# A change to a kernel

A Trainium2 kernel in Tile for eight cores. Each change is traced through the code before it is run; then its result is given, and at the end why.

## The inputs

From the reference program:

~~~python
D_MODEL = 1024
BATCH = 1
SEQ = 512
DEPTH = 2
N_GROUPS = 4
GROUP_WIDTH = D_MODEL // N_GROUPS
D_MIX = N_GROUPS * GROUP_WIDTH
HEAD_DIM = 64
N_HEADS_G = GROUP_WIDTH // HEAD_DIM
RWKV_LORA = 32
RWKV_DECAY_SCALE = math.exp(-0.5)
RWKV_LNX_EPS = 64e-5
RWKV_IN = 3 * GROUP_WIDTH + 2 * RWKV_LORA
RWKV_COLS = RWKV_IN + GROUP_WIDTH
BRANCH_COLS = 4 * GROUP_WIDTH
W_IN_COLS = RWKV_COLS + 3 * BRANCH_COLS
CONV_WIDTH = 3
MOBA_BLOCK = 256
MOBA_TOPK = 3
MOBA_QBLOCK = 128
RET_CHUNK = 128
REL_BUCKETS = 32
REL_MAX_DIST = 128
NORM_EPS = 1e-6
kernel_name = "hymba_style_rwkv7_conv_moba_retnet_hybrid"
_drawn_inputs = setup_float32
def setup_float32(seed: int = 0) -> dict:
    key = jax.random.key(0)
    ks = jax.random.split(key, 17)
    f32 = jnp.float32
    nrm = lambda k, shape: jax.random.normal(k, shape, f32)
    G, L = GROUP_WIDTH, RWKV_LORA
    return {
        "x": nrm(ks[0], (BATCH, SEQ, D_MODEL)),
        "norm_w": 1.0 + 0.02 * nrm(ks[1], (DEPTH, D_MODEL)),
        "w_in": nrm(ks[2], (DEPTH, D_MODEL, W_IN_COLS)) * D_MODEL ** -0.5,
        "w_out": nrm(ks[3], (DEPTH, D_MIX, D_MODEL)) * D_MIX ** -0.5,
        "rwkv_mu": jax.random.uniform(ks[4], (DEPTH, RWKV_IN), f32),
        "rwkv_w0": 0.5 * nrm(ks[5], (DEPTH, G)),
        "rwkv_w2": nrm(ks[6], (DEPTH, L, G)) * 0.5 * L ** -0.5,
        "rwkv_a0": 0.5 * nrm(ks[7], (DEPTH, G)),
        "rwkv_a2": nrm(ks[8], (DEPTH, L, G)) * 0.5 * L ** -0.5,
        "rwkv_k_k": 0.85 + 0.05 * nrm(ks[9], (DEPTH, G)),
        "rwkv_k_a": 1.0 + 0.05 * nrm(ks[10], (DEPTH, G)),
        "rwkv_r_k": 0.1 * nrm(ks[11], (DEPTH, N_HEADS_G, HEAD_DIM)),
        "rwkv_lnx_w": 1.0 + 0.02 * nrm(ks[12], (DEPTH, G)),
        "rwkv_lnx_b": 0.02 * nrm(ks[13], (DEPTH, G)),
        "conv_w": nrm(ks[14], (DEPTH, CONV_WIDTH, G)) * CONV_WIDTH ** -0.5,
        "rel_bias": 0.5 * nrm(ks[15], (REL_BUCKETS, N_HEADS_G)),
        "final_norm_w": 1.0 + 0.02 * nrm(ks[16], (D_MODEL,)),
    }
def setup_float32(seed=0):
    import zlib
    import numpy as np
    out = dict(_drawn_inputs(seed))
    spreads = {}
    factors = {'rwkv_k_k': 8.0,
     'rwkv_lnx_w': 6.953,
     'rwkv_lnx_b': 6.882,
     'final_norm_w': 8.165,
     'rel_bias': 3.522}
    for name, (base, spread) in spreads.items():
        noise = np.random.default_rng([zlib.crc32(name.encode()), seed]).standard_normal(out[name].shape)
        drawn = base * np.exp(spread * noise) if base else spread * noise
        out[name] = __import__('jax').numpy.asarray(drawn.astype(out[name].dtype))
    for name, factor in factors.items():
        out[name] = (out[name] * factor).astype(out[name].dtype)
    return out
def setup_inputs():
    return {k: jnp.asarray(v).astype(jnp.bfloat16) for k, v in setup_float32(0).items()}
~~~

## The kernel

This version passes the check below. Parts that the changes do not touch are left out, as marked.

~~~python
import math
import ml_dtypes
import numpy as np
import concourse.bass as bass
from concourse import mybir
bf = mybir.dt.bfloat16
f32 = mybir.dt.float32
ACT = mybir.ActivationFunctionType
OP = mybir.AluOpType
GROUPS = [list(range(8))]
T, D, L = 512, 1024, 2
C = 64
DECAY = math.exp(-0.5)
NEG = -1.0e30
NP_ = 14
(MU_R, MU_K, MU_V, MU_L, W0, A0, K_K, K_A, R_K, LNW, LNB, CW0, CW1, CW2) = range(NP_)
def input_shard_spec():
    hd = ("core_b", "hbm")
    return {
        "x": (None, ("core_a", "core_b", "hbm"), None),
        "rwkv_w0": (None, hd),
        "rwkv_w2": (None, None, hd),
# ... lines 23 to 32 left out
def _bucket(d):
    d = np.asarray(d)
    df = np.maximum(d, 1).astype(np.float32)
    large = 16 + (np.log(df / np.float32(16)) / np.float32(math.log(8.0)) * np.float32(16)).astype(np.int32)
    large = np.minimum(large, 31)
    return np.where(d < 16, d, large)
def _pack(parts, rows=128):
    offs, arrs, o = {}, [], 0
    for k, v in parts.items():
        offs[k] = (o, v.shape[1])
        arrs.append(v)
        o += v.shape[1]
    return offs, np.concatenate(arrs, 1).astype(ml_dtypes.bfloat16)
def _consts():
# ... lines 47 to 53 left out
    rw = {
# ... lines 55 to 58 left out
        "scanm": np.tile((np.arange(256) % 64 != 0).astype(np.float32), (128, 1)),
# ... lines 60 to 64 left out
    th = (1.0 / (10000.0 ** np.linspace(0.0, 1.0, 32, dtype=np.float32))).astype(np.float32)
# ... lines 66 to 68 left out
    at = {
        "flip": eye[::-1].copy(),
        "swp": swp,
        "cos": np.concatenate([np.ones((64, T)), cs], 0),
        "sin": np.concatenate([np.zeros((64, T)), sn], 0),
    }
# ... lines 75 to 82 left out
def _decay_tables():
    out = np.zeros((4, 128, T), np.float32)
    s = np.arange(128)[:, None]
    t = np.arange(T)[None, :]
    for h in range(4):
        lg = math.log(1.0 - 2.0 ** (-5.0 - h))
        out[h] = np.where(t >= s, np.exp(lg * np.maximum(t - s, 0)), 0.0)
    return out.reshape(512, T).astype(ml_dtypes.bfloat16)
def kernel(tc, ins, outs):
    nc = tc.nc
    V, S, G, PE = nc.vector, nc.scalar, nc.gpsimd, nc.tensor
    pid = nc.partition_id()
    (co, carr), (ro, rarr), (ao, aarr), oarr = _consts()
    NT = max(rarr.shape[1], aarr.shape[1])
# ... lines 97 to 110 left out
    SYNC = mybir.DependencyInfo(mybir.DependencyClass.Sync, mybir.DependencyReason.DATA)
    with contextlib.ExitStack() as es:
        pool = es.enter_context(tc.sbuf_pool(name="glob", bufs=1))
        dpool = es.enter_context(tc.tile_pool(name="dr", bufs=1, space=bass.MemoryType.DRAM))
        def sb(shape, dt, name):
            return pool.tile(shape, dt, name=name)
# ... lines 117 to 128 left out
        def load_nw(l, eng):
            src = ins["norm_w"][l] if l < 2 else ins["final_norm_w"]
            src = src[0:D]
            src = bass.AP(tensor=src.tensor, offset=src.offset, ap=[[512, 2], [0, 64], [1, 512]])
            return [eng.dma_start(out=nws[l][:], in_=src)]
# ... lines 134 to 136 left out
        K = {k: cst[:, o:o + n] for k, (o, n) in co.items()}
# ... lines 138 to 140 left out
        held = []
        def load_w(l, slots, eng, hold=False):
            wv = ins["w_in"][l].rearrange("(k p) c -> p k c", p=128)
            for q in slots:
                rwo = (0, None, 256, 1088, 512, 1344, 832, 1600, 1856)[q]
                ato = (2112, 3136, 2368, 3392, 2624, 3648, 2880, 3904, 2112)[q]
                if q == 1:
                    base = isat * (ato - 768) + isat * h64 + 768
                else:
                    base = h64 + isat * (ato - rwo) + rwo
                i = eng.dma_start(out=wts[l][:, :, q, :], in_=wv[:, :, bass.ds(base, 64)])
                if hold:
                    held.append(i)
        def load_wo(l):
            wov = ins["w_out"][l].rearrange("(a e c p) n -> e a p c n", a=2, e=2, c=4, p=64)
            for e in range(2):
                for a in range(2):
                    held.append(nc.sync.dma_start(out=wos[l][64 * e:64 * e + 64, 4 * a:4 * a + 4, :], in_=wov[e, a]))
# ... lines 159 to 173 left out
        def late_params():
            for p, v in ((LNW, "rwkv_lnx_w"), (LNB, "rwkv_lnx_b")):
                held.append(nc.gpsimd.dma_start(out=prow[:, p, :], in_=ins[v][:, :]))
            held.append(nc.gpsimd.dma_start(out=prow[:, R_K, :], in_=ins["rwkv_r_k"][:, 0, :]))
            held.append(nc.gpsimd.dma_start(out=prow[:, CW0:CW0 + 3, :], in_=ins["conv_w"][:, :, :]))
            held.append(V.tensor_copy(lw[64:128, :, :], lw[0:64, :, :]))
        dect = sb([128, 512], bf, "dect")
        bv = sb([1, 640], bf, "bv")
        bdram = dpool.tile([1, 640], bf, name="bdram")
# ... lines 183 to 187 left out
        cdg = [sb([128, 3, 128], bf, f"cdg{l}") for l in range(L)]
# ... lines 189 to 191 left out
        NOSYNC = mybir.DependencyInfo(mybir.DependencyClass.NoSync, mybir.DependencyReason.DATA)
        def prm_cols(psum, lo, hi):
            pps = psum([128, hi - lo, 2], bf)
            for i in range(lo, hi):
                for th in range(2):
                    PE.transpose(pps[64 * th:64 * th + 64, i - lo, :], prow[:, i, :], K["eye"][0:2, 0:2])
            V.tensor_copy(prm[:, lo:hi, :], pps[:])
        def params(psum):
            prm_cols(psum, 0, A0 + 1)
            V.tensor_scalar(omu[:], prm[:, 0:4, :], -1.0, 1.0, OP.mult, OP.add)
            V.tensor_scalar(hwa[:], prm[:, W0:A0 + 1, :], 0.5, None, OP.mult)
        def params2(psum):
            prm_cols(psum, A0 + 1, NP_)
            V.tensor_scalar(hka[:, 0, :], prm[:, K_A, :], 0.5, None, OP.mult)
            V.tensor_scalar(hka[:, 1, :], prm[:, K_A, :], -0.5, 1.0, OP.mult, OP.add)
        def warm(psum, n, rhs=None, after=None):
            if rhs is None:
                rhs = last_pl[0][:].rearrange("p b t -> p (b t)")
            wps_ = psum([128, math.prod(rhs.shape[1:])])
            for i in range(n):
                for d in range(2):
                    m = PE.matmul(wps_[64 * d:64 * d + 64, :], lhsT=K["eye"][:, 64 * d:64 * d + 64], rhs=rhs, start=True, stop=True)
                    if after is not None and i + d == 0:
                        tc.add_manual_dep(m.ins, after.ins.name, NOSYNC, reason="filler behind this")
        last_pl = [None]
        def bias_table(psum):
            for i, (a, b) in enumerate(((0, 512), (512, 640))):
                bps = psum([1, 512])
                PE.matmul(bps[:, 0:b - a], lhsT=rb[:], rhs=oneh[:, a:b], start=True, stop=True)
                S.copy(bv[:, a:b], bps[:, 0:b - a])
            nc.gpsimd.dma_start(out=bdram[:], in_=bv[:])
            bsrc = bdram[0:1, 0:512]
            bsrc = bass.AP(tensor=bsrc.tensor, offset=bsrc.offset, ap=[[1, 128], [1, 512]])
            return nc.gpsimd.dma_start(out=btab[:], in_=bsrc)
        hTs = [[sb([128, 8, 4, 64], bf, f"hT{l}{d}") for d in range(2)] for l in range(L)]
        ymine = sb([128, 512], bf, "ymine")
        yalls = [sb([128, 8, 64], bf, f"yall{l}") for l in range(L)]
        fin = [sb([128, 8, 256], bf, f"fin{d}") for d in range(2)]
# ... lines 230 to 234 left out
        QRI = sb([128, 4, 3, 64], bf, "QRI")
        ysq = sb([128, 4, 65], f32, "ysq")
        HPZ = sb([128, 4, 2, 64], f32, "HPZ")
# ... lines 238 to 241 left out
        def init_consts():
            V.memset(ysq[:, :, 64:65], 64e-5)
            V.memset(Pt[:, :, 0:1], 1.0)
            V.memset(halo[0:64, :], 0.0)
            V.memset(rsb[0:64, :], 1.0)
            V.memset(qsc[0:64, 0:1], 0.125)
            V.memset(qsc[64:128, 0:1], 1.0)
            V.memset(qsc[0:64, 1:2], 1.0)
            V.memset(qsc[64:128, 1:2], 0.125)
        def rstd(xh, name, psb, split=False):
            ss = [pool.tile([128, 1], f32, name=f"ss{name}{h}") for h in range(2)]
            nps = psb.tile([128, 1], f32, name="nps", tag="p0")
            for h in range(2):
                junk = pool.tile([128, 256], bf, name=f"junk{h}", tag=f"junk{h}")
                if split and h == 1:
                    V.scalar_tensor_tensor(junk[:], xh[h], 1.0, xh[h], OP.mult, OP.mult, accum_out=ss[h][:])
                else:
                    S.activation(junk[:], xh[h], ACT.Square, accum_out=ss[h][:])
                m = PE.matmul(nps[:], lhsT=pairt[:], rhs=ss[h][:], start=h == 0, stop=h == 1)
            warm(lambda sh: psb.tile(sh, f32, name='wm', tag='p2'), 5, K["eye"].unsqueeze(1).broadcast_to([128, 2, 128]), m)
            rst = pool.tile([128, 1], f32, name=f"rst{name}")
            ms = pool.tile([128, 1], f32, name=f"ms{name}")
            mi = V.tensor_scalar(ms[:], nps[:], 1e-6, None, OP.add)
            pw = G.tensor_tensor(rst[:], ms[:], mhalf[:, 0:1], OP.pow)
            return rst, mi, pw
        def boundary(xh, nw, name, psb, cc, sems, hT, split=False):
            xnw = [pool.tile([128, 256], bf, name=f"xnw{h}", tag=f"xnw{h}") for h in range(2)]
# ... lines 269 to 274 left out
            if not split:
                tc.add_manual_dep(x1.ins, mi.ins.name, NOSYNC, reason="the mean square goes first")
            rdg = pool.tile([128, 128], bf, name="rdg", tag="rdg")
            V.tensor_scalar(rdg[:], K["eye"], rst[:], None, OP.mult)
            tps = psb.tile([128, 4, 2, 64], f32, name="tps", tag="p1b")
# ... lines 280 to 282 left out
            for d in range(2):
                pl = pool.tile([128, 4, 64], bf, name=f"pl{d}{name}")
                c = (S.copy if d == 0 else V.tensor_copy)(pl[:], tps[:, :, d, :])
                pls.append((pl, c))
            for d in range(2):
                cc.remote_dma_broadcast_einops(
# ... lines 289 to 293 left out
            if not split:
                warm(lambda sh: psb.tile(sh, f32, name="wm", tag="p2"), 12, xs[:, 0:256], m2)
            return pls[1][1], pls[0][1], m2, pw
        def rwkv(l, open_exchange):
            hT = hTs[l]
            wt = wts[l]
            def hx(k, th):
                return hT[k // 4][:, 4 * th:4 * th + 4, k % 4, :]
            def P(i):
                return prm[:, i, l:l + 1]
            with contextlib.ExitStack() as e2:
                wp = e2.enter_context(tc.sbuf_pool(name=f"rw{l}", bufs=1))
                pp = e2.enter_context(tc.psum_pool(name=f"rp{l}", bufs=1))
                def w(name, shape=(128, 256), dt=bf):
                    return wp.tile(list(shape), dt, name=f"{name}_{l}")
                cnt = [0, 0]
                def ps(shape, dt=f32):
                    cnt[0] += 1
                    return pp.tile(shape, dt, name=f"ps{cnt[0]}_{l}", tag=f"b{cnt[0] % ring[0]}")
                ring = [6]
                def side(shape, dt=f32):
                    cnt[1] += 1
                    return pp.tile(shape, dt, name=f"sd{cnt[1]}_{l}", tag=f"s{cnt[1] % 2}")
                TH = (slice(0, 64), slice(64, 128))
                def proj(wfn, half, p):
                    for k in range(4 * half, 4 * half + 4):
                        for th in range(2):
                            PE.matmul(p[TH[th]], lhsT=wfn(k), rhs=hx(k, th), start=k == 0, stop=k == 7)
                def side_piece(q, k0, k1, p):
                    for k in range(k0, k1):
                        for th in range(2):
                            PE.matmul(p[TH[th]], lhsT=wt[:, k, q, :], rhs=hx(k, th), start=k == 0, stop=k == 7)
                def side_half(q, half, p):
                    proj(lambda k: wt[:, k, q, :], half, p)
                def mix(p, mi, out, eng=V):
                    t1 = wp.tile([128, 256], f32, name=f"mx{mi}_{l}")
                    S.activation(t1[:], p[:], ACT.Copy, scale=omu[:, mi, l:l + 1])
                    V.scalar_tensor_tensor(out[:, 1:256], p[:, 0:255], P(mi), t1[:, 1:256], OP.mult, OP.add)
                    V.tensor_copy(halo[64:128, mi:mi + 1], p[0:64, 255:256])
                    eng.tensor_scalar(out[:, 0:1], halo[:, mi:mi + 1], P(mi), t1[:, 0:1], OP.mult, OP.add)
                def v3(t):
                    return t[:].rearrange("p (c t) -> p c t", c=4)
                def dmm(out, lh, rh, start=True, stop=True, cs_=range(4)):
                    for c in cs_:
                        for th in range(2):
                            PE.matmul(out(TH[th], c), lhsT=lh(TH[th], c), rhs=rh(TH[th], c), start=start, stop=stop)
                mask4 = K["mask"].rearrange("p (a t) -> p a t", a=2).unsqueeze(1).broadcast_to([128, 4, 2, 64])
                maskl4 = K["maskl"].unsqueeze(1).broadcast_to([128, 4, 64])
                eye4 = K["eye64"].unsqueeze(1).broadcast_to([128, 4, 64])
                ey = K["eye"]
                if l == 0:
                    G.tensor_copy(QRI[:, :, 2, :], eye4)
                    G.memset(HPZ[:], 0.0)
                warm(ps, 13 if l == 0 else 12)
                man = tc.manual_schedule(engines={mybir.EngineType.PE, mybir.EngineType.Activation, mybir.EngineType.DVE, mybir.EngineType.Pool})
                man.__enter__()
                pk, lo, pr, pv = [ps([128, 256]) for _ in range(4)]
                for q, p in ((2, pk), (1, lo), (0, pr)):
                    side_half(q, 0, p)
                for q, p in ((2, pk), (1, lo), (0, pr)):
                    side_half(q, 1, p)
                side_half(4, 0, pv)
                if l == 0:
                    params(side)
                    params2(side)
                    warm(side, 4)
                lm, km, rm, vm = w("lm"), w("km"), w("rm"), w("vm")
                mix(pk, MU_K, km)
                mix(lo, MU_L, lm)
                pbc = side([128, 2, 256])
                pgh = side([128, 2, 256])
                pb, pc, pg, ph = pbc[:, 0], pbc[:, 1], pgh[:, 0], pgh[:, 1]
                side_half(3, 0, pb)
                sq = w("sq")
                S.activation(sq[:], km[:], ACT.Square, scale=P(K_K))
                nps = ps([128, 4])
                for c in range(4):
                    for th in range(2):
                        PE.matmul(nps[TH[th], c:c + 1], lhsT=sq[TH[th], 64 * c:64 * c + 64], rhs=K["blk"][TH[th], 64 * th:64 * th + 1], start=True, stop=True)
                ssb = w("ssb", (128, 4), f32)
                V.tensor_scalar(ssb[:], nps[:], 1e-24, None, OP.max)
                rin = w("rin", (128, 4))
                G.tensor_tensor(rin[:], ssb[:], mhalf[:], OP.pow)
                lt = w("lt")
                i = S.activation(lt[:], lm[:], ACT.Tanh)
                if l == 0:
                    late_loads(i)
# ... lines 381 to 383 left out
                for th in range(2):
                    PE.matmul(wps[TH[th], :], lhsT=lw[64 * th:64 * th + 32, l, :], rhs=lt[64 * th:64 * th + 32, :], start=True, stop=True,
                              tile_position=(64 * th, 64 * th))
                for th in range(2):
                    PE.matmul(aps[TH[th], :], lhsT=lw[64 * th + 32:64 * th + 64, l, :], rhs=lm[64 * th + 32:64 * th + 64, :], start=True, stop=True,
                              tile_position=(64 * th + 32, 64 * th))
                side_half(4, 1, pv)
                side_half(3, 1, pb)
                tw = w("tw", dt=f32)
                S.activation(tw[:], wps[:], ACT.Tanh, bias=hwa[:, 0, l:l + 1], scale=0.5)
                ta = w("ta")
                S.activation(ta[:], aps[:], ACT.Tanh, bias=hwa[:, 1, l:l + 1], scale=0.5)
                ff = w("ff")
                S.activation(ff[:], ta[:], ACT.Identity, bias=hka[:, 1, l:l + 1], scale=hka[:, 0, l:l + 1])
                sg = w("sg", dt=f32)
                V.tensor_scalar(sg[:], tw[:], 1.0, None, OP.add)
                cs = w("cs", dt=f32)
                V.tensor_tensor_scan(cs[:], K["scanm"], sg[:], 0.0, OP.mult, OP.add)
                cs3 = cs[:].rearrange("p (c t) -> p c t", c=4)
                rinv = ps([128, 256])
                for c in range(4):
                    for th in range(2):
                        PE.matmul(rinv[TH[th], 64 * c:64 * c + 64], lhsT=rin[TH[th], c:c + 1].broadcast_to([64, 64]), rhs=ey[TH[th], 64 * th:64 * th + 64], start=True, stop=True)
                kp = w("kp")
                G.tensor_tensor(kp[:], km[:], ff[:], OP.mult)
                pinv = w("pinv", (128, 4, 64), f32)
                S.activation(pinv[:], cs3, ACT.Exp, scale=0.5 * DECAY)
                S.activation(Pt[:, :, 1:65], cs3, ACT.Exp, scale=-0.5 * DECAY)
                side_half(5, 0, pc)
                side_half(5, 1, pc)
                side_half(6, 0, pg)
                side_half(6, 1, pg)
                kkn = w("kkn")
                V.scalar_tensor_tensor(kkn[:], km[:], P(K_K), rinv[:], OP.mult, OP.mult)
                abk = w("abk")
                V.scalar_tensor_tensor(abk[:], ta[:], 1.0, kkn[:], OP.add, OP.mult)
                nB = w("nB", (128, 4, 64))
                V.scalar_tensor_tensor(nB[:], v3(abk), -0.5, pinv[:], OP.mult, OP.mult)
                V.tensor_tensor(QRI[:, :, 0, :], v3(kkn), Pt[:, :, 0:64], OP.mult)
                Kt = w("Kt", (128, 4, 64))
                G.tensor_tensor(Kt[:], v3(kp), pinv[:], OP.mult)
                G.tensor_tensor(QRI[:, :, 1, :], v3(rm), Pt[:, :, 1:65], OP.mult)
                v1, v2 = w("v1", dt=f32), w("v2", (128, 257), f32)
                G.memset(v2[0:64, 0:1], 0.0)
                S.activation(v2[:, 1:257], pv[:], ACT.Copy, scale=P(MU_V))
                S.activation(v1[:], pv[:], ACT.Copy, scale=omu[:, MU_V, l:l + 1])
                G.tensor_copy(v2[64:128, 0:1], v2[0:64, 256:257])
                G.tensor_tensor(vm[:], v1[:], v2[:, 0:256], OP.add)
                pbs, tcg, pcs, c3 = w("pbs"), w("tcg"), w("pcs"), w("c3")
                tg = w("tg")
                cc_ = w("cc", (128, 258))
                cu = w("cu", (128, 258))
                n1p, ntp = ps([128, 4, 64]), ps([128, 4, 64])
                dmm(lambda s, c: n1p[s, c], lambda s, c: QRI[s, c, 0, :], lambda s, c: nB[s, c])
                dmm(lambda s, c: ntp[s, c], lambda s, c: nB[s, c], lambda s, c: QRI[s, c, 0, :])
                N1, NT = w("N1", (128, 4, 64)), w("NT", (128, 4, 64))
                V.tensor_tensor(N1[:], n1p[:], maskl4, OP.mult)
                V.tensor_tensor(NT[:], ntp[:], mask4[:, :, 0, :], OP.mult)
                S.copy(pbs[:], pb)
                S.copy(cc_[:, 2:258], pc)
                side_half(7, 0, ph)
                Ktok = w("Ktok", (128, 4, 64))
                MB = w("MB", (128, 4, 2, 64))
                def tok_major(dst, src):
                    t_ = ps([128, 4, 64], bf)
                    for c in range(4):
                        for th in range(2):
                            PE.transpose(t_[TH[th], c, :], src[TH[th], c, :], ey[TH[th], 64 * th:64 * th + 64])
                    S.copy(dst, t_[:])
                def arb():
                    ab_ = ps([128, 4, 64])
                    dmm(lambda s, c: ab_[s, c], lambda s, c: nB[s, c], lambda s, c: QRI[s, c, 1, :])
                    V.tensor_tensor(MB[:, :, 0, :], ab_[:], mask4[:, :, 1, :], OP.mult)
                X0 = w("X0", (128, 4, 2, 64))
                xprev = [X0[:, 0:2]]
                xa = lambda s, c: X0[s, c]
                def square(lev, Pn, PT_):
                    q1 = ps([128, 4, 64])
                    dmm(lambda s, c: q1[s, c], lambda s, c: Pn[s, c, :], lambda s, c: PT_[s, c, :])
                    P1 = w(f"P1{lev}", (128, 4, 64))
                    V.tensor_copy(P1[:], q1[:])
                    P0 = None
                    if lev < 4:
                        q0 = ps([128, 4, 64])
                        dmm(lambda s, c: q0[s, c], lambda s, c: PT_[s, c, :], lambda s, c: Pn[s, c, :])
                        P0 = w(f"P0{lev}", (128, 4, 64))
                        S.copy(P0[:], q0[:])
                    return P0, P1
                def apply(lev, xacc, PT_):
                    xpa, xpb = ps([128, 2, 2, 64]), ps([128, 2, 2, 64])
                    na, nb = w(f"Xa{lev}", (128, 2, 2, 64)), w(f"Xb{lev}", (128, 2, 2, 64))
                    for c in range(4):
                        for th in range(2):
                            s = TH[th]
                            o = (xpa, xpb)[c // 2][s, c % 2]
                            PE.matmul(o, lhsT=PT_[s, c, :], rhs=xacc(s, c), start=True, stop=c < 2)
                            if c >= 2:
                                PE.matmul(o, lhsT=ey[s, 64 * th:64 * th + 64], rhs=xacc(s, c), start=False, stop=True)
                    V.tensor_tensor(na[:], xpa[:], xprev[0], OP.add)
                    S.copy(nb[:], xpb[:])
                    xprev[0] = na[:]
                    return lambda s, c: (na, nb)[c // 2][s, c % 2]
                Pn, PT_ = N1, NT
                Pq = square(0, Pn, PT_)
                MK = w("MK", (128, 4, 2, 64))
                kps = ps([128, 4, 2, 64])
                dmm(lambda s, c: kps[s, c], lambda s, c: Kt[s, c], lambda s, c: QRI[s, c, 0:2, :])
                V.tensor_tensor(MK[:, :, 0, :], kps[:, :, 0, :], mask4[:, :, 0, :], OP.mult)
                tq = ps([128, 4, 64], bf)
                for c in range(4):
                    for th in range(2):
                        PE.transpose(tq[TH[th], c, :], QRI[TH[th], c, 0, :], ey[TH[th], 64 * th:64 * th + 64])
                S.copy(X0[:, :, 0, :], tq[:])
                Vt = w("Vt", (128, 4, 64))
                tv = ps([128, 4, 64])
                vm3 = v3(vm)
                for c in range(4):
                    for th in range(2):
                        PE.matmul(tv[TH[th], c, :], lhsT=vm3[TH[th], c, :], rhs=K["vcen"][TH[th], :], start=True, stop=True)
                S.copy(Vt[:], tv[:])
                Pq1 = square(1, *Pq)
                av = ps([128, 4, 64])
                dmm(lambda s, c: av[s, c], lambda s, c: MK[s, c, 0, :], lambda s, c: Vt[s, c, :])
                S.copy(X0[:, :, 1, :], av[:])
                side_piece(7, 4, 8, ph)
                rk, gs = w("rk"), w("gs")
                gl, bg, bon = w("gl"), w("bg"), w("bon")
                G.tensor_tensor(rk[:], rm[:], kp[:], OP.mult)
                V.tensor_tensor(MK[:, :, 1, :], kps[:, :, 1, :], mask4[:, :, 1, :], OP.mult)
                for lev in range(5):
                    nxt = Pq1 if lev == 0 else square(lev + 1, *Pq) if lev < 4 else None
                    xa = apply(lev, xa, PT_)
                    PT_ = Pq[1]
                    Pq = nxt
                    if lev == 0:
                        tok_major(Ktok[:], Kt)
                        G.tensor_scalar(rblk[l][:], K["blk"], P(R_K), None, OP.mult)
                        for j in range(3):
                            G.tensor_scalar(cdg[l][:, j, :], K["eye"], P(CW0 + j), None, OP.mult)
                    if lev == 1:
                        tok_major(MB[:, :, 1, :], nB)
                        arb()
                    if lev == 2:
                        S.activation(tg[:], pg, ACT.Tanh, scale=0.5)
                        V.tensor_tensor(cu[:, 2:258], ph, cc_[:, 2:258], OP.mult)
                        G.memset(cu[0:64, 0:2], 0.0)
                        G.tensor_copy(cu[64:128, 0:2], cu[0:64, 256:258])
                    if lev == 3:
                        V.scalar_tensor_tensor(gs[:], tg[:], 1.0, pg, OP.add, OP.mult)
                        G.tensor_scalar(gl[:], gs[:], P(LNW), 0.5, OP.mult, OP.mult)
                    if lev == 4 and l == 0:
                        open_exchange()
                    if lev == 1:
                        pcg_ = side([128, 2, 256])
                        pcg, bo = pcg_[:, 0], pcg_[:, 1]
                    if lev >= 1:
                        side_piece(8, 2 * lev - 2, 2 * lev, pcg)
                    if lev == 4:
                        S.activation(tcg[:], pcg, ACT.Tanh, scale=0.5)
                        V.scalar_tensor_tensor(pcs[:], tcg[:], 1.0, pcg, OP.add, OP.mult)
                xa = apply(5, xa, PT_)
                def ZW(s, c, a):
                    return xa(s, c)[:, a, :]
                gfa, gfb = ps([128, 2, 2, 64]), ps([128, 2, 2, 64])
                FGa = w("FGa", (128, 2, 2, 64))
                FGb = w("FGb", (128, 2, 2, 64))
                SG = w("SG", (128, 4, 2, 64))
                def gfmm(c):
                    for th in range(2):
                        s = TH[th]
                        o = (gfa, gfb)[c // 2][s, c % 2]
                        PE.matmul(o, lhsT=ZW(s, c, 0), rhs=MB[s, c, :, :], start=True, stop=c < 2)
                        if c >= 2:
                            PE.matmul(o, lhsT=ey[s, 64 * th:64 * th + 64], rhs=QRI[s, c, 1:3, :], start=False, stop=True)
                gfmm(0)
                gfmm(1)
                hp = ps([128, 4, 64])
                for c in range(4):
                    for th in range(2):
                        s = TH[th]
                        PE.matmul(hp[s, c], lhsT=Ktok[s, c, :], rhs=Vt[s, c, :], start=True, stop=False)
                        PE.matmul(hp[s, c], lhsT=MB[s, c, 1, :], rhs=ZW(s, c, 1), start=False, stop=True)
                gfmm(2)
                gfmm(3)
                V.tensor_tensor(FGa[:], gfa[:], QRI[:, 0:2, 1:3, :], OP.add)
                V.tensor_tensor(HPZ[:, :, 0, :], hp[:], Pt[:, :, 64:65].broadcast_to([128, 4, 64]), OP.mult)
                S.copy(FGb[:], gfb[:])
                def FG(s, c, a):
                    return (FGa, FGb)[c // 2][s, c % 2, a, :]
                g0 = ps([128, 64])
                for th in range(2):
                    PE.matmul(g0[TH[th], :], lhsT=FG(TH[th], 0, 1), rhs=ey[TH[th], 64 * th:64 * th + 64], start=True, stop=True)
                S.activation(SG[:, 1, 1, :], g0[:], ACT.Copy, scale=Pt[:, 0, 64:65])
                V.tensor_copy(SG[:, 1, 0, :], HPZ[:, 0, 0, :])
                PE.matmul(bo, lhsT=rblk[l][:], rhs=rk[:], start=True, stop=True)
                cvp = side([128, 256])
                for j in range(3):
                    PE.matmul(cvp[:], lhsT=cdg[l][:, j, :], rhs=cu[:, j:j + 256], start=j == 0, stop=j == 2)
                yT = pp.tile([128, 4, 64], f32, name=f"yT_{l}", tag="b4")
                yp = pp.tile([128, 4, 64], f32, name=f"yp_{l}", tag="b5")
                ring[0] = 4
                def yterm(n, th, c):
                    s = TH[th]
                    first = c == 0 and n == 0
                    last = n == (1 if th == 0 and c == 0 else 2)
                    a, b = ((lambda: (MK[s, c, 1, :], Vt[s, c, :])), (lambda: (MB[s, c, 0, :], ZW(s, c, 1))), (lambda: (FG(s, c, 0), Sx(th, c))))[n]()
                    PE.matmul(yp[s, c], lhsT=a, rhs=b, start=first, stop=last, skip_group_check=True)
                    PE.matmul(yT[s, c], lhsT=b, rhs=a, start=first, stop=last, skip_group_check=True)
                H1 = TH[1]
                S1 = w("S1", (128, 4, 64))
                def Sx(th, c):
                    return SG[TH[0], c, 0, :] if th == 0 else S1[TH[1], c, :]
                for j in (1, 2):
                    sp = ps([128, 2, 64])
                    for th in range(2):
                        PE.matmul(sp[TH[th]], lhsT=FG(TH[th], j, 1), rhs=SG[TH[th], j], start=True, stop=True)
                    V.scalar_tensor_tensor(SG[:, j + 1], sp[:], Pt[:, j, 64:65], HPZ[:, j], OP.mult, OP.add)
                    if j == 1:
                        V.scalar_tensor_tensor(c3[:], cvp[:], 0.5, pbs[:], OP.mult, OP.mult)
                    if j == 2:
                        V.tensor_tensor(bon[:], bo, vm[:], OP.mult)
                        G.tensor_scalar(bon[:], bon[:], P(LNB), 0.5, OP.add, OP.mult)
                        G.tensor_tensor(bg[:], bon[:], gs[:], OP.mult)
                    if j == 1:
                        for th in range(2):
                            G.tensor_tensor(ymine[64:128, 256 * th:256 * th + 256], c3[TH[th], :], pcs[TH[th], :], OP.mult)
                    for c in range(4):
                        for th in range(2):
                            yterm(j - 1, th, c)
                    warm(ps, 2, Vt[:].rearrange("p c t -> p (c t)"))
                sp = ps([128, 64])
                PE.matmul(sp[0:64], lhsT=FG(TH[0], 3, 1), rhs=SG[TH[0], 3, 0, :], start=True, stop=True)
                V.scalar_tensor_tensor(S1[64:128, 0, :], sp[0:64, :], Pt[0:64, 3, 64:65], HPZ[0:64, 3, 0, :], OP.mult, OP.add)
                gt = ps([128, 3, 64], bf)
                for j in range(3):
                    PE.transpose(gt[H1, j, :], SG[H1, j + 1, 1, :], ey[H1, 64:128])
                GT = w("GT", (128, 3, 64))
                S.copy(GT[H1], gt[H1])
                for c in range(1, 4):
                    yterm(2, 0, c)
                warm(ps, 2, Vt[:].rearrange("p c t -> p (c t)"))
                sa = ps([128, 3, 64])
                for j in range(3):
                    PE.matmul(sa[H1, j, :], lhsT=GT[H1, j, :], rhs=S1[H1, 0, :], start=True, stop=True)
                V.tensor_tensor(S1[H1, 1:4, :], sa[H1], SG[H1, 1:4, 0, :], OP.add)
                warm(ps, 2, SG[:, 2:4].rearrange("p c a t -> p (c a t)"))
                for c in range(4):
                    yterm(2, 1, c)
                S.activation(ysq[:, :, 0:64], yp[:], ACT.Square, scale=0.125)
                st = w("st", (128, 4), f32)
                V.tensor_reduce(st[:], ysq[:], mybir.AxisListType.X, OP.add)
                yr = w("yr", (128, 4))
                G.tensor_tensor(yr[:], st[:], mhalf[:], OP.pow)
                warm(ps, 8, SG[:, 2:4].rearrange("p c a t -> p (c a t)"))
                yg = w("yg", dt=f32)
                V.tensor_tensor(yg[:], yT[:].rearrange("p c t -> p (c t)"), gl[:], OP.mult)
                rbp = ps([128, 256])
                for c in range(4):
                    for th in range(2):
                        PE.matmul(rbp[TH[th], 64 * c:64 * c + 64], lhsT=yr[TH[th], c:c + 1].broadcast_to([64, 64]), rhs=ey[TH[th], 64 * th:64 * th + 64], start=True, stop=True)
                y1 = w("y1")
                V.tensor_tensor(y1[:], yg[:], rbp[:], OP.mult)
                for th in range(2):
                    V.tensor_tensor(ymine[0:64, 256 * th:256 * th + 256], y1[TH[th], :], bg[TH[th], :], OP.add)
                warm(ps, 10, yr[:].unsqueeze(2).broadcast_to([128, 4, 64]))
                man.__exit__(None, None, None)
        def attn(l, open_exchange):
            hT = hTs[l]
            wt = wts[l]
            with contextlib.ExitStack() as e2:
                wp = e2.enter_context(tc.sbuf_pool(name=f"at{l}", bufs=1))
                pp = e2.enter_context(tc.psum_pool(name=f"ap{l}", bufs=1))
                def w(name, shape=(128, 512), dt=bf):
                    return wp.tile(list(shape), dt, name=f"{name}_{l}")
                cnt = [0]
                ring = [0]
                def ps(shape, dt=f32):
                    cnt[0] += 1
                    return pp.tile(shape, dt, name=f"as{cnt[0]}_{l}", tag=f"b{cnt[0] % 7}")
                U = slice(64, 128)
                man = tc.manual_schedule(engines={mybir.EngineType.PE, mybir.EngineType.Activation, mybir.EngineType.DVE, mybir.EngineType.Pool})
                man.__enter__()
                if l == 0:
                    late_loads(bias_table(ps))
                warm(ps, 11 if l == 0 else 12)
                hall = lambda k: hT[k // 4][:, :, k % 4, :]
                def proj_half(p, q, half):
                    for k in range(4 * half, 4 * half + 4):
                        PE.matmul(p[:], lhsT=wt[:, k, 2 * q:2 * q + 2, :].rearrange("p a b -> p (a b)"), rhs=hall(k), start=k == 0, stop=k == 7)
# ... lines 673 to 677 left out
                qr, kr = w("qr"), w("kr")
                S.activation(qr[:], pq[:], ACT.Copy, scale=qsc[:, 0:1])
                S.activation(kr[:], pk[:], ACT.Copy, scale=qsc[:, 1:2])
                def rot_a(r, name):
                    sp = ps([128, 512])
                    PE.matmul(sp[U, :], lhsT=K["swp"][U, 64:128], rhs=r[U, :], start=True, stop=True)
                    t1, t2 = w(name + "1"), w(name + "2")
                    G.tensor_tensor(t1[U, :], r[U, :], K["cos"][U, :], OP.mult)
                    V.tensor_tensor(t2[U, :], sp[U, :], K["sin"][U, :], OP.mult)
                    return t1, t2
                def rot_b(t, name):
                    ro = w(name + "3")
                    V.tensor_tensor(ro[U, :], t[0][U, :], t[1][U, :], OP.add)
                    return ro
                pvt = ps([128, 4, 128])
                def vproj(tt):
                    for k in range(8):
                        for e in range(2):
                            PE.matmul(pvt[64 * e:64 * e + 64, tt, :], lhsT=hT[k // 4][:, 2 * tt + e, k % 4, :], rhs=wt[:, k, 4:6, :], start=k == 0, stop=k == 7)
                scs, mxs, exs, ens = {}, {}, {}, {}
                PT = w("PT", (128, 4, 512))
                def score(i):
                    n = 128 * (i + 1)
                    sc = ps([128, 512])
                    PE.matmul(sc[:, 0:n], lhsT=K["flip"], rhs=btab[:, 512 - n:512], start=True, stop=False)
                    PE.matmul(sc[:, 0:n], lhsT=qr[0:64, 128 * i:128 * i + 128], rhs=kr[0:64, 0:n], start=False, stop=True)
                    scs[i] = sc
                def soft(i):
                    n = 128 * (i + 1)
                    mx = w(f"mx{i}", (128, 1), f32)
                    V.tensor_reduce(mx[:], scs[i][:, 0:n], mybir.AxisListType.X, OP.max, negate=True)
                    ex = w(f"ex{i}", (128, n))
                    sm = w(f"sm{i}", (128, 1), f32)
                    S.activation(ex[:], scs[i][:, 0:n], ACT.Exp, bias=mx[:], accum_out=sm[:])
                    exs[i] = (ex, sm)
                def normp(i):
                    n = 128 * (i + 1)
                    ex, sm = exs[i]
                    rc = w(f"rc{i}", (128, 1), f32)
                    V.reciprocal(rc[:], sm[:])
                    en = w(f"en{i}", (128, n))
                    V.tensor_scalar(en[:], ex[:], rc[:], None, OP.mult)
                    ens[i] = en
                def trans(i):
                    tp = ps([128, 4, 128], bf)
                    for kb in range(i + 1):
                        PE.transpose(tp[:, kb, :], ens[i][:, 128 * kb:128 * kb + 128], K["eye"])
                    (V.tensor_copy if i % 2 == 0 else S.copy)(PT[:, 0:i + 1, 128 * i:128 * i + 128], tp[:, 0:i + 1, :])
                tq_ = rot_a(qr, "rq")
                vproj(0)
# ... lines 728 to 737 left out
                vt = w("vt", (128, 4, 128))
                S.copy(vt[:], pvt[:])
                RT = w("RT", (128, 4, 512))
                for kb in range(4):
# ... lines 742 to 753 left out
                po = pp.tile([128, 512], f32, name=f"po_{l}", tag="b7")
# ... lines 755 to 764 left out
                rv = w("rv", (128, 4), f32)
                V.tensor_scalar(rv[:], vp[:], 1.0 / 64, 1e-6, OP.mult, OP.add)
                rr = w("rr", (128, 4))
                G.tensor_tensor(rr[:], rv[:], mhalf[:], OP.pow)
# ... lines 769 to 774 left out
                tg = w("tg")
                S.activation(tg[:], pg[:], ACT.Tanh, scale=0.5)
                gs = w("gs")
                V.scalar_tensor_tensor(gs[:], tg[:], 1.0, pg[:], OP.add, OP.mult)
                for kb in range(4):
                    PE.matmul(po[0:64, 128 * kb:512], lhsT=vt[:, kb, 0:64], rhs=PT[:, kb, 128 * kb:512], start=kb == 0, stop=kb == 3)
                rbp = ps([128, 512])
                for i in range(4):
                    PE.matmul(rbp[U, 128 * i:128 * i + 128], lhsT=rr[:, i:i + 1].broadcast_to([128, 64]), rhs=K["eye"], start=True, stop=True)
                S.copy(rsb[U, :], rbp[U, :])
                y1 = w("y1")
                V.tensor_tensor(y1[:], po[:], rsb[:], OP.mult)
                V.scalar_tensor_tensor(ymine[:], y1[:], 0.5, gs[:], OP.mult, OP.mult)
                warm(ps, 34, PT[:, 0, 0:512])
                man.__exit__(None, None, None)
        init_consts()
        with tc.collective(replica_groups=GROUPS, shared_outs=[hTs[0][0][:], hTs[0][1][:]], sems=2) as cc:
            plc, plc0, m2, pw = boundary([xs[:, 0:256], xs[:, 256:512]], nws[0], "0", psb, cc, cc.sems, hTs[0], split=True)
        for p, v in ((K_K, "rwkv_k_k"), (K_A, "rwkv_k_a")):
            i = nc.gpsimd.dma_start(out=prow[:, p, :], in_=ins[v][:, :])
            tc.add_manual_dep(i.ins, pw.ins.name, NOSYNC, reason="behind the first norm")
        late_params()
        load_w(0, [3, 5], nc.sync, hold=True)
        held.append(nc.sync.dma_start(out=tcst[:, NT1:NT], in_=tdram[bass.ds(isat * 128, 128), NT1:NT]))
        load_w(0, [6, 7, 8], nc.sync, hold=True)
        held.append(nc.sync.dma_start(out=dect[:], in_=ddram[bass.ds((pid % 4) * 128, 128), :]))
        held.extend(load_nw(1, nc.sync))
        def late_loads(after):
            n = len(held)
            load_wo(0)
            load_w(1, [1, 2, 0, 4, 3, 5, 6, 7, 8], nc.sync, hold=True)
            held.extend(load_nw(2, nc.sync))
            load_wo(1)
            for i in held[n:]:
                tc.add_manual_dep(i.ins, after.ins.name, SYNC, reason="behind the loads of this layer")
        for i in held:
            tc.add_manual_dep(i.ins, plc.ins.name, SYNC, reason="after the first exchange starts")
        psb0.__exit__(None, None, None)
        plf = last_pl[0]
        def layers(mixer, cc):
# ... lines 815 to 817 left out
            def open_exchange():
                cc.remote_dma_broadcast_einops(first[:], warmup8[:], remote_sem=cc.sems[6], repeat="R p f -> S p R f")
                cc.wait_inc(cc.sems[6], 16, acquire=[first[:]])
            for l in range(L):
                mixer(l, open_exchange)
                yall = yalls[l]
                cc.remote_dma_broadcast_einops(yall[:], ymine[:], remote_sem=cc.sems[l], rearrange="R p (S t) -> S p R t")
                cc.wait_inc(cc.sems[l], 16, acquire=[yall[:]])
                psbc = tc.psum_pool(name=f"psb{l + 1}{an}", bufs=1)
                psb = psbc.__enter__()
                ops_ = [psb.tile([128, 256], f32, name=f"ops{h}", tag=("p1", "p3")[h]) for h in range(2)]
                for h in range(2):
                    for n, xa in enumerate(xadd):
                        for d in range(2):
                            PE.matmul(ops_[h][64 * d:64 * d + 64, :], lhsT=K["eye"][:, 64 * d:64 * d + 64], rhs=xa[h], start=n == 0, stop=False)
                for h in range(2):
                    for r in range(8):
# ... lines 835 to 837 left out
                warm(lambda sh: psb.tile(sh, f32, name="wm", tag="p2"), 2, xs[:, 0:256], m)
                xh = [o[:] for o in ops_]
                if l == 0:
                    pc1, pc0, _, _ = boundary(xh, nws[1], f"1{an}", psb, cc, cc.sems[2:4], hTs[1])
                    his, los = [], []
                    for h in range(2):
                        xhi = sb([128, 256], bf, f"xhi{h}{an}")
                        c = S.copy(xhi[:], xh[h])
                        tc.add_manual_dep(c.ins, pc0.ins.name, NOSYNC, reason="behind the exchange")
                        xlo = sb([128, 256], bf, f"xlo{h}{an}")
                        c = V.tensor_tensor(xlo[:], xh[h], xhi[:], OP.subtract)
                        tc.add_manual_dep(c.ins, pc1.ins.name, NOSYNC, reason="behind the exchange")
                        his.append(xhi[:])
                        los.append(xlo[:])
                    xadd = [his, los]
                else:
                    rst, _, _ = rstd(xh, f"2{an}", psb)
                    for d in range(2):
# ... lines 856 to 871 left out
~~~

## The check

Each version is built for the chip and then run in the instruction-level simulator with its race detector on. The run must end, and the outputs must be finite and agree with the reference within bounds. A version can fail by a data race, a semaphore race, a deadlock, NaN or inf, wrong values, a read of memory that it has not written, or a refusal by the build. The simulator fills memory that was never written with NaN and refuses most reads of bytes that still belong to an earlier tile. Tile gives a tile its slot at its first write; tiles of one tag take their slots in the order in which the code first writes them, while other ready work may be reordered; a deadlock over slots is found when the kernel is built. The race detector takes semaphore waits and drains, with what follows from them, as order. Queue order serves between TensorE's matmuls and transposes, except in the row-tile case below; on another engine it does not order a compute instruction's write after an earlier compute instruction's read, whatever the distance. It also counts as data races, when nothing orders them, two engines on one PSUM bank and 32-partition quadrant, reads included; two matmuls from different row tiles of one tiling mode into one bank and quadrant; and two Pool instructions in which different Q7 cores both read or both write the same 16 partitions, the cores being counted from each operand's start partition. A wait on an engine's compute instruction covers its earlier compute instructions. Most reads of SBUF or PSUM bytes last written under another tensor's name are refused, padding included.

## Change 1, to the kernel above

~~~diff
--- before.py
+++ after.py
@@ -436,12 +436,23 @@
                 n1p, ntp = ps([128, 4, 64]), ps([128, 4, 64])
                 dmm(lambda s, c: n1p[s, c], lambda s, c: QRI[s, c, 0, :], lambda s, c: nB[s, c])
                 dmm(lambda s, c: ntp[s, c], lambda s, c: nB[s, c], lambda s, c: QRI[s, c, 0, :])
+                MK = w("MK", (128, 4, 2, 64))
+                kps = ps([128, 4, 2, 64])
+                dmm(lambda s, c: kps[s, c], lambda s, c: Kt[s, c], lambda s, c: QRI[s, c, 0:2, :])
+                S.copy(pbs[:], pb)
+                S.copy(cc_[:, 2:258], pc)
                 N1, NT = w("N1", (128, 4, 64)), w("NT", (128, 4, 64))
                 V.tensor_tensor(N1[:], n1p[:], maskl4, OP.mult)
                 V.tensor_tensor(NT[:], ntp[:], mask4[:, :, 0, :], OP.mult)
-                S.copy(pbs[:], pb)
-                S.copy(cc_[:, 2:258], pc)
-                side_half(7, 0, ph)
+                V.tensor_tensor(MK[:, :, 0, :], kps[:, :, 0, :], mask4[:, :, 0, :], OP.mult)
+                Vt = w("Vt", (128, 4, 64))
+                tv = ps([128, 4, 64])
+                vm3 = v3(vm)
+                for c in range(4):
+                    for th in range(2):
+                        PE.matmul(tv[TH[th], c, :], lhsT=vm3[TH[th], c, :], rhs=K["vcen"][TH[th], :], start=True, stop=True)
+                S.copy(Vt[:], tv[:])
+                side_piece(7, 0, 2, ph)
                 Ktok = w("Ktok", (128, 4, 64))
                 MB = w("MB", (128, 4, 2, 64))
                 def tok_major(dst, src):
@@ -483,38 +494,26 @@
                     S.copy(nb[:], xpb[:])
                     xprev[0] = na[:]
                     return lambda s, c: (na, nb)[c // 2][s, c % 2]
-                Pn, PT_ = N1, NT
-                Pq = square(0, Pn, PT_)
-                MK = w("MK", (128, 4, 2, 64))
-                kps = ps([128, 4, 2, 64])
-                dmm(lambda s, c: kps[s, c], lambda s, c: Kt[s, c], lambda s, c: QRI[s, c, 0:2, :])
-                V.tensor_tensor(MK[:, :, 0, :], kps[:, :, 0, :], mask4[:, :, 0, :], OP.mult)
+                Ps = [(N1, NT), square(0, N1, NT)]
+                V.tensor_tensor(MK[:, :, 1, :], kps[:, :, 1, :], mask4[:, :, 1, :], OP.mult)
+                av = ps([128, 4, 64])
+                dmm(lambda s, c: av[s, c], lambda s, c: MK[s, c, 0, :], lambda s, c: Vt[s, c, :])
                 tq = ps([128, 4, 64], bf)
                 for c in range(4):
                     for th in range(2):
                         PE.transpose(tq[TH[th], c, :], QRI[TH[th], c, 0, :], ey[TH[th], 64 * th:64 * th + 64])
-                S.copy(X0[:, :, 0, :], tq[:])
-                Vt = w("Vt", (128, 4, 64))
-                tv = ps([128, 4, 64])
-                vm3 = v3(vm)
-                for c in range(4):
-                    for th in range(2):
-                        PE.matmul(tv[TH[th], c, :], lhsT=vm3[TH[th], c, :], rhs=K["vcen"][TH[th], :], start=True, stop=True)
-                S.copy(Vt[:], tv[:])
-                Pq1 = square(1, *Pq)
-                av = ps([128, 4, 64])
-                dmm(lambda s, c: av[s, c], lambda s, c: MK[s, c, 0, :], lambda s, c: Vt[s, c, :])
+                side_piece(7, 2, 4, ph)
                 S.copy(X0[:, :, 1, :], av[:])
-                side_piece(7, 4, 8, ph)
+                Ps.append(square(1, *Ps[1]))
+                V.tensor_copy(X0[:, :, 0, :], tq[:])
+                side_piece(7, 4, 6, ph)
                 rk, gs = w("rk"), w("gs")
                 gl, bg, bon = w("gl"), w("bg"), w("bon")
                 G.tensor_tensor(rk[:], rm[:], kp[:], OP.mult)
-                V.tensor_tensor(MK[:, :, 1, :], kps[:, :, 1, :], mask4[:, :, 1, :], OP.mult)
                 for lev in range(5):
-                    nxt = Pq1 if lev == 0 else square(lev + 1, *Pq) if lev < 4 else None
-                    xa = apply(lev, xa, PT_)
-                    PT_ = Pq[1]
-                    Pq = nxt
+                    xa = apply(lev, xa, Ps[lev][1])
+                    if lev < 3:
+                        Ps.append(square(lev + 2, *Ps[lev + 2]))
                     if lev == 0:
                         tok_major(Ktok[:], Kt)
                         G.tensor_scalar(rblk[l][:], K["blk"], P(R_K), None, OP.mult)
@@ -533,15 +532,9 @@
                         G.tensor_scalar(gl[:], gs[:], P(LNW), 0.5, OP.mult, OP.mult)
                     if lev == 4 and l == 0:
                         open_exchange()
-                    if lev == 1:
-                        pcg_ = side([128, 2, 256])
-                        pcg, bo = pcg_[:, 0], pcg_[:, 1]
-                    if lev >= 1:
-                        side_piece(8, 2 * lev - 2, 2 * lev, pcg)
-                    if lev == 4:
-                        S.activation(tcg[:], pcg, ACT.Tanh, scale=0.5)
-                        V.scalar_tensor_tensor(pcs[:], tcg[:], 1.0, pcg, OP.add, OP.mult)
-                xa = apply(5, xa, PT_)
+                    if lev == 0:
+                        side_piece(7, 6, 8, ph)
+                xa = apply(5, xa, Ps[5][1])
                 def ZW(s, c, a):
                     return xa(s, c)[:, a, :]
                 gfa, gfb = ps([128, 2, 2, 64]), ps([128, 2, 2, 64])
@@ -575,10 +568,12 @@
                     PE.matmul(g0[TH[th], :], lhsT=FG(TH[th], 0, 1), rhs=ey[TH[th], 64 * th:64 * th + 64], start=True, stop=True)
                 S.activation(SG[:, 1, 1, :], g0[:], ACT.Copy, scale=Pt[:, 0, 64:65])
                 V.tensor_copy(SG[:, 1, 0, :], HPZ[:, 0, 0, :])
+                pcg = side([128, 256])
+                cvb = side([128, 2, 256])
+                cvp, bo = cvb[:, 0], cvb[:, 1]
                 PE.matmul(bo, lhsT=rblk[l][:], rhs=rk[:], start=True, stop=True)
-                cvp = side([128, 256])
                 for j in range(3):
-                    PE.matmul(cvp[:], lhsT=cdg[l][:, j, :], rhs=cu[:, j:j + 256], start=j == 0, stop=j == 2)
+                    PE.matmul(cvp, lhsT=cdg[l][:, j, :], rhs=cu[:, j:j + 256], start=j == 0, stop=j == 2)
                 yT = pp.tile([128, 4, 64], f32, name=f"yT_{l}", tag="b4")
                 yp = pp.tile([128, 4, 64], f32, name=f"yp_{l}", tag="b5")
                 ring[0] = 4
@@ -599,18 +594,15 @@
                         PE.matmul(sp[TH[th]], lhsT=FG(TH[th], j, 1), rhs=SG[TH[th], j], start=True, stop=True)
                     V.scalar_tensor_tensor(SG[:, j + 1], sp[:], Pt[:, j, 64:65], HPZ[:, j], OP.mult, OP.add)
                     if j == 1:
-                        V.scalar_tensor_tensor(c3[:], cvp[:], 0.5, pbs[:], OP.mult, OP.mult)
+                        V.scalar_tensor_tensor(c3[:], cvp, 0.5, pbs[:], OP.mult, OP.mult)
                     if j == 2:
                         V.tensor_tensor(bon[:], bo, vm[:], OP.mult)
                         G.tensor_scalar(bon[:], bon[:], P(LNB), 0.5, OP.add, OP.mult)
                         G.tensor_tensor(bg[:], bon[:], gs[:], OP.mult)
-                    if j == 1:
-                        for th in range(2):
-                            G.tensor_tensor(ymine[64:128, 256 * th:256 * th + 256], c3[TH[th], :], pcs[TH[th], :], OP.mult)
                     for c in range(4):
                         for th in range(2):
                             yterm(j - 1, th, c)
-                    warm(ps, 2, Vt[:].rearrange("p c t -> p (c t)"))
+                    side_half(8, j - 1, pcg)
                 sp = ps([128, 64])
                 PE.matmul(sp[0:64], lhsT=FG(TH[0], 3, 1), rhs=SG[TH[0], 3, 0, :], start=True, stop=True)
                 V.scalar_tensor_tensor(S1[64:128, 0, :], sp[0:64, :], Pt[0:64, 3, 64:65], HPZ[0:64, 3, 0, :], OP.mult, OP.add)
@@ -629,6 +621,7 @@
                 warm(ps, 2, SG[:, 2:4].rearrange("p c a t -> p (c a t)"))
                 for c in range(4):
                     yterm(2, 1, c)
+                S.activation(tcg[:], pcg[:], ACT.Tanh, scale=0.5)
                 S.activation(ysq[:, :, 0:64], yp[:], ACT.Square, scale=0.125)
                 st = w("st", (128, 4), f32)
                 V.tensor_reduce(st[:], ysq[:], mybir.AxisListType.X, OP.add)
@@ -637,6 +630,9 @@
                 warm(ps, 8, SG[:, 2:4].rearrange("p c a t -> p (c a t)"))
                 yg = w("yg", dt=f32)
                 V.tensor_tensor(yg[:], yT[:].rearrange("p c t -> p (c t)"), gl[:], OP.mult)
+                V.scalar_tensor_tensor(pcs[:], tcg[:], 1.0, pcg[:], OP.add, OP.mult)
+                for th in range(2):
+                    V.tensor_tensor(ymine[64:128, 256 * th:256 * th + 256], c3[TH[th], :], pcs[TH[th], :], OP.mult)
                 rbp = ps([128, 256])
                 for c in range(4):
                     for th in range(2):
~~~

### Trace

1. The diff, hunk by hunk.
   - Hunk 1: `MK`, `kps` and its `dmm` move up to just after `ntp`. The copies `pbs` and `cc_` go before `N1`/`NT`. `MK[:, :, 0, :]`, `tv` and `Vt` move up. `side_half(7, 0, ph)` becomes `side_piece(7, 0, 2, ph)`. Tags b0..b5 are touched.
   - Hunk 2: the `Pn/PT_/Pq/Pq1` chain becomes the list `Ps`. `av` comes before `tq`, `X0[:, :, 0, :]` is copied by VectorE, and `MK[:, :, 1, :]` comes earlier. Pieces 2..4 and 4..6 of q=7 are placed, and `apply` runs before `square` in each level.
   - Hunk 3: the q=8 pieces and `tcg`/`pcs` leave the level loop; `side_piece(7, 6, 8, ph)` goes into level 0.
   - Hunk 4: `pcg` becomes its own side tile, and `cvp` and `bo` become the halves of `cvb`.
   - Hunk 5: the Pool writes of `ymine[64:128]` and two `warm(ps, 2, ...)` go; `side_half(8, j - 1, pcg)` comes in.
   - Hunks 6 and 7: `tcg`, `pcs` and the `ymine[64:128]` writes now come near the end, the latter on VectorE.

2. Names. `w("MK")`, `w("Vt")`, `kps`, `tv` and `vm3` each occur once after the change, since the old lines are deleted. `X0` and `xprev` are still created before `tq`. `vm`, `Kt`, `QRI` and `MK` are written above every read that has moved up: `G.tensor_tensor(vm[:], ...)`, the `Kt` line and both `QRI` lines precede `n1p`. No unwritten bytes are read.

3. Does the list give each level the same power? `Ps[0]=(N1,NT)`, `Ps[1]=square(0)`, `Ps[2]=square(1, *Ps[1])`.
   - Level 0: `apply(0, NT)`, then `square(2, *Ps[2])` gives `Ps[3]`.
   - Level 1: `apply(1, Ps[1][1])`, then `square(3, *Ps[3])`.
   - Level 2: `apply(2, Ps[2][1])`, then `square(4, *Ps[4])`, which makes only `q1` and returns `(None, P1)`.
   - Levels 3 and 4 use `Ps[3][1]` and `Ps[4][1]`; the last call uses `Ps[5][1]`.
   
   The old chain used `NT`, the results of `square(0)` to `square(3)`, then `square(4)`. The sequence is the same, with the same tile names `P1{lev}`, and `None` is never used as an operand.

4. Ring of `ps`, six tags. Part of the count (`wps`, `aps`) is in left-out lines; taking them as two tiles, `rinv` is 9 and `n1p`, `ntp` are 10, 11 (b4, b5). A different hidden count shifts all labels alike, while the distance of six stays.
   - `kps` 12 b0 follows `nps`, read by `ssb`. `tv` 13 b1 follows the tile read by `tw`.
   - `square(0)`: 14 b2 and 15 b3. The former is behind `ta`, the latter behind `rinv`, whose reader is `kkn`.
   - `av` 16 b4 is behind `N1`; `tq` 17 b5 is behind `NT`.
   - `square(1)`: 18 b0 and 19 b1.

   Is `kps` still needed when 18 is first written? Its last read, `V.tensor_tensor(MK[:, :, 1, :], kps[:, :, 1, :], ...)`, now stands before `av`, thus before `square(1)`. Had that line stayed in its old place below, PE would wait on a later VectorE read; the move closes it. `tv` was read by `S.copy(Vt[:], tv[:])` before 19.

5. Middle trips. `apply(0)` takes 20, 21 (b2, b3), behind the `P10`/`P00` copies. `square(2)` takes 22, 23 (b4, b5); 22 needs `av` read by `S.copy(X0[:, :, 1, :], av[:])`, and 23 needs `tq` read by `V.tensor_copy(X0[:, :, 0, :], tq[:])`. Both are above the loop. `tok_major` takes 24 b0. Level 1 takes 25 to 28, then 29, 30; level 2 takes 31, 32 and 33; level 3 takes 34, 35; level 4 takes 36, 37; the last `apply` takes 38, 39. Every tile is evacuated inside the helper that made it. `gfa`, `gfb`, `hp`, `g0` are 40 to 43 (b4, b5, b0, b1), as before, since the number of tiles up to here is unchanged. `yT` and `yp` on b4, b5 follow the reads by `FGa` and `FGb`.

6. After `ring[0] = 4`, two warm tiles fewer shift the tags. The three `sp` tiles are 44 b0, 45 b1, 46 b2; `gt` is 47 b3; warm 48 b0; `sa` 49 b1; warm 50, 51; `rbp` 52 b0; warm 53 b1. Previous owners: `hp` was read by `HPZ`, `g0` by `SG`, 38 and 39 by `na` and `nb`, 44 by `SG[:, 2]`, 45 by `SG[:, 3]`, 46 by `S1`, 47 by `GT`, 49 by the `S1` add; warm 48 has no reader. Each reader is written above the new first write, so no cycle arises in the manual order.

7. Side ring. In layer 0, `params`, `params2` and warm take 1 to 3, `pbc` 4 (s0), `pgh` 5 (s1), `pcg` 6 (s0), `cvb` 7 (s1). In layer 1 these four are 1 to 4 (s1, s0, s1, s0). `pcg` follows `pbc`, whose readers `S.copy(pbs[:], pb)` and `S.copy(cc_[:, 2:258], pc)` are far above. `cvb` follows `pgh`, whose last reader is `gs` at level 3. `cvb` is 2 x 256 fp32 = 2048 bytes, one bank.

8. Are the accumulations whole? `ph` gets k 0..2, 2..4, 4..6 and, at level 0, 6..8, with start at k=0 and stop at k=7; `cu` reads `ph` at level 2. `pg`, in the same bank, closed before `ph` started, and the Trainium skill's PSUM page says that a start clears bits and not data, so `pg` stays. `pcg` gets k 0..4 at j=1 and 4..8 at j=2, alone in its bank. In `cvb`, `bo` is one complete matmul; then `cvp` starts at j=0, clears bits and accumulates three taps. No group in a bank is interrupted by another's start.

9. Row tiles and banks. `proj` uses all 128 rows, so it has one row tile; `kps` and `tv` pair row half `th` with output half `th`, so different row tiles write different quadrants. `tcg` (ScalarE) and `pcs` (VectorE) both read `pcg`, but `pcs` takes `tcg` as an operand and is therefore ordered behind it. `c3` and `bon` both read `cvb` on VectorE only, after the last matmul there. `X0` has two writers on disjoint columns, and `apply` depends on both.

10. `ymine[64:128]` on VectorE: for th=0 the inputs start at partition 0 and the output at 64; for th=1 all start at 64. Both SBUF inputs share a quadrant, which the VectorE page of the Trainium skill asks for. `pcs` has one PSUM input, `pcg`, and one SBUF input. Does the broadcast still read finished data? It is issued after `mixer` returns and reads `ymine[:]`, so Tile makes it wait for these writes. In layer 1 the overwrite must follow the earlier send's read; Tile tracks that by access, whichever engine writes.

11. Waits that left with the Pool blocks: Pool no longer waits on `c3` and `pcs`. Its neighbours become `bg` and `yr`. `bg` still takes `bon` and `gs`, and `yr` takes `st` and `mhalf`; `mhalf` is read full height from partition 0 as before, so each Q7 core keeps its partitions. The removed warms only read `Vt` into scratch.

12. Later reads of `wt[:, k, 8, :]` and `hTs[l]`: both are per-layer tiles, and the second layer's loads go to `wts[1]`. No SBUF tile is added.

13. Weighing: no fault found. The riskiest new access is `square(1)` reusing the bank of `kps`, and the moved `V.tensor_tensor(MK[:, :, 1, :], kps[:, :, 1, :], ...)` closes it. The remaining doubt is the left-out lines around `wps`/`aps`. The forecast is that this version passes.

Verdict before the run: it passes the check (chance of passing: 90 in 100).

### Result

The version passed the check.

## Why change 1 passed

A near version deadlocked:

~~~text
concourse.bass_interp.DeadlockException: Deadlock detected!
Tile ps18_0_658 (needed by I-659, InstMatmult from kernel.py::339) is waiting for a slot of tag 'b0' of pool 'rp0' (bufs=1); all of that tag's slots are held by ps12_0_579.
If the tiles on a line above must be live at the same time, raise bufs= for their tag or give some of them another tag.
Core 0, ins I-660, InstMatmult from kernel.py::339 deadlocked waiting for instruction I-659, InstMatmult from kernel.py::339 to start in instruction I-660
Core 0, ins I-661, InstMatmult from kernel.py::339 deadlocked waiting for instruction I-660, InstMatmult from kernel.py::339 to start in instruction I-661
[cut]
~~~

From that version to this one:

~~~diff
--- before.py
+++ after.py
@@ -496,4 +496,5 @@
                     return lambda s, c: (na, nb)[c // 2][s, c % 2]
                 Ps = [(N1, NT), square(0, N1, NT)]
+                V.tensor_tensor(MK[:, :, 1, :], kps[:, :, 1, :], mask4[:, :, 1, :], OP.mult)
                 av = ps([128, 4, 64])
                 dmm(lambda s, c: av[s, c], lambda s, c: MK[s, c, 0, :], lambda s, c: Vt[s, c, :])
@@ -506,5 +507,4 @@
                 Ps.append(square(1, *Ps[1]))
                 V.tensor_copy(X0[:, :, 0, :], tq[:])
-                V.tensor_tensor(MK[:, :, 1, :], kps[:, :, 1, :], mask4[:, :, 1, :], OP.mult)
                 side_piece(7, 4, 6, ph)
                 rk, gs = w("rk"), w("gs")
~~~

The most fragile place is tag `b0`, where `square(1, *Ps[1])` takes the bank of `kps`. In `ps`, `cnt[0] % 6` puts tile 12 (`kps`, counting the opening `warm`) and tile 18 (the first tile of `square(1)`) on one tag with bufs=1. Tile 18 gets the slot only after the last read of tile 12. The moved `V.tensor_tensor(MK[:, :, 1, :], kps[:, :, 1, :], mask4[:, :, 1, :], OP.mult)` stands above `square(1)`, so that read precedes the demand.

The near version has this line below `square(1)`, and its build reports `ps18_0_658` waiting for `b0`, held by `ps12_0_579`. The message names the tiles by number, not by variable; the count ties them to `square(1)` and `kps`. Under `manual_schedule` VectorE comes to that read of `kps` after `V.tensor_copy(P1[:], q1[:])`, which itself needs tile 18: a cycle.

The kernel before the change also read `kps[:, :, 1, :]` after `square(1)`. There `kps` was tile 14 on `b2`, next wanted by tile 20 in `apply(0)`, below that read. Moving `kps` up two tiles removed the margin. The rule is Tile's slot order, stated with the check and shown by the message.

On a chip. No chip run of this version is shown, and a pass in the simulator leaves that open.

The trace in hindsight. The forecast was right. Step 4 decided it: it placed `kps` and `square(1)` on `b0` and said that with the `MK` line below "PE would wait on a later VectorE read", which the near run shows. Its guess that `wps`/`aps` are two tiles is borne out by `ps12` and `ps18` on `b0`. Step 7 also rested on left-out lines, for the side count; the pass shows no failure there.

Step 11 is false in "Its neighbours become `bg` and `yr`": the removed Pool block ran at j == 1, so the nearest printed Pool compute instructions are `gl` at level 3 before it and `G.tensor_scalar(bon[:], ...)` at j == 2 after it. The conclusion does not depend on it.

To carry over. When a tile of a one-slot ring is allocated earlier, recount which later tile takes its tag and check that every read of the moved tile stands above that tile's first write, on an engine whose order is fixed by a manual schedule.
